# A change to a kernel

A Trainium2 kernel in Tile. Each change is traced through the code before it is run; then its result is given, and at the end why.

## The inputs

From the reference program:

~~~python
D_MODEL = 2048
BATCH = 1
SEQ = 256
DEPTH = 2
CHUNK = 64
Q_BLOCK = 128
N_A_LAYERS = DEPTH // 2
N_B_LAYERS = DEPTH - N_A_LAYERS
EPS = 1e-6
GLA_HEADS = 4
GLA_QK_DIM = D_MODEL // 2
GLA_V_DIM = D_MODEL
GLA_DK = GLA_QK_DIM // GLA_HEADS
GLA_DV = GLA_V_DIM // GLA_HEADS
GLA_GATE_RANK = 16
GLA_GATE_TAU = 16.0
GLA_IN_DIM = 2 * GLA_QK_DIM + 2 * GLA_V_DIM + GLA_GATE_RANK
SB_HEADS = 16
SB_HEAD_DIM = D_MODEL // SB_HEADS
SB_KV_HEADS = 4
SB_GROUP = SB_HEADS // SB_KV_HEADS
SB_KV_DIM = SB_KV_HEADS * SB_HEAD_DIM
D_FF = 4 * D_MODEL
kernel_name = "yoco_gla_stickbreaking_hybrid"
_first_inputs = setup_inputs
_narrow_inputs = setup_inputs
_drawn_inputs = setup_inputs
def setup_inputs(seed: int = 0) -> dict:
    key = jax.random.key(seed)
    ks = jax.random.split(key, 16)
    def nrm(k, shape, fan_in):
        return jax.random.normal(k, shape, jnp.float32) * (fan_in ** -0.5)
    def gain(k, shape):
        return 1.0 + 0.01 * jax.random.normal(k, shape, jnp.float32)
    return {
        "x": jax.random.normal(ks[0], (BATCH, SEQ, D_MODEL), jnp.float32),
        "norm1_g": gain(ks[1], (DEPTH, D_MODEL)),
        "norm2_g": gain(ks[2], (DEPTH, D_MODEL)),
        "gla_w_in": nrm(ks[3], (N_A_LAYERS, D_MODEL, GLA_IN_DIM), D_MODEL),
        "gla_w_gate_up": nrm(ks[4], (N_A_LAYERS, GLA_GATE_RANK, GLA_QK_DIM), GLA_GATE_RANK),
        "gla_b_gate": 0.1 * jax.random.normal(ks[5], (N_A_LAYERS, GLA_QK_DIM), jnp.float32),
        "gla_head_g": gain(ks[6], (N_A_LAYERS, GLA_DV)),
        "gla_w_out": nrm(ks[7], (N_A_LAYERS, GLA_V_DIM, D_MODEL), GLA_V_DIM),
        "kv_norm_g": gain(ks[8], (D_MODEL,)),
        "kv_w": nrm(ks[9], (D_MODEL, 2 * SB_KV_DIM), D_MODEL),
        "sb_w_q": nrm(ks[10], (N_B_LAYERS, D_MODEL, SB_HEADS * SB_HEAD_DIM), D_MODEL),
        "sb_w_out": nrm(ks[11], (N_B_LAYERS, SB_HEADS * SB_HEAD_DIM, D_MODEL), SB_HEADS * SB_HEAD_DIM),
        "mlp_w_up": nrm(ks[12], (DEPTH, D_MODEL, D_FF), D_MODEL),
        "mlp_w_down": nrm(ks[13], (DEPTH, D_FF, D_MODEL), D_FF),
        "final_g": gain(ks[14], (D_MODEL,)),
    }
def setup_inputs(seed=0):
    import zlib
    import numpy as np
    out = dict(_first_inputs(seed))
    spreads = {}
    factors = {'norm1_g': 4.491, 'norm2_g': 5.073, 'gla_head_g': 8.0, 'kv_norm_g': 8.0, 'final_g': 5.561}
    for name, (base, spread) in spreads.items():
        noise = np.random.default_rng([zlib.crc32(name.encode()), seed]).standard_normal(out[name].shape)
        drawn = base * np.exp(spread * noise) if base else spread * noise
        out[name] = __import__('jax').numpy.asarray(drawn.astype(out[name].dtype))
    for name, factor in factors.items():
        out[name] = (out[name] * factor).astype(out[name].dtype)
    return out
def setup_inputs(seed=0):
    out = dict(_narrow_inputs(seed))
    wider = {'norm2_g': 4.46, 'gla_head_g': 4.25, 'kv_norm_g': 9.81, 'final_g': 6.28}
    for name, times in wider.items():
        mean = out[name].mean()
        out[name] = (mean + times * (out[name] - mean)).astype(out[name].dtype)
    return out
def setup_inputs(seed=0):
    import zlib
    import numpy as np
    out = dict(_drawn_inputs(seed))
    spreads = {}
    factors = {}
    for name, (base, spread) in spreads.items():
        noise = np.random.default_rng([zlib.crc32(name.encode()), seed]).standard_normal(out[name].shape)
        drawn = base * np.exp(spread * noise) if base else spread * noise
        out[name] = __import__('jax').numpy.asarray(drawn.astype(out[name].dtype))
    for name, factor in factors.items():
        out[name] = (out[name] * factor).astype(out[name].dtype)
    return out
~~~

## The kernel

This version passes the check below.

~~~python
import math
from contextlib import ExitStack
import concourse.bass as bass
import concourse.tile as tile
from concourse import mybir
from concourse._compat import with_exitstack
F32 = mybir.dt.float32
F32R = mybir.dt.float32r
U32 = mybir.dt.uint32
AF = mybir.ActivationFunctionType
ALU = mybir.AluOpType
AX = mybir.AxisListType
P = 128
D = 2048
KT = D // P
T = 256
NT = T // P
FF = 8192
NQ = FF // D
CH = 512
NCH = D // CH
EPS = 1e-6
GLA_H = 4
DK = 256
DV = 512
TAU = 16.0
LEVELS = (64, 32, 16, 8, 4, 2, 1)
KVH = 4
GRP = 4
HD = 128
@with_exitstack
def yoco_kernel(ctx: ExitStack, tc: tile.TileContext, a: dict):
    nc = tc.nc
    V, S, PE = nc.vector, nc.scalar, nc.tensor
    S.preload_act_table_set("natural_log_exp_and_others")
    const = ctx.enter_context(tc.tile_pool(name="const", bufs=1))
    actp = ctx.enter_context(tc.tile_pool(name="actp", bufs=2))
    wraw = ctx.enter_context(tc.tile_pool(name="wraw", bufs=3))
    wsp = ctx.enter_context(tc.tile_pool(name="wsp", bufs=3))
    tmp = ctx.enter_context(tc.tile_pool(name="tmp", bufs=12))
    half = ctx.enter_context(tc.tile_pool(name="half", bufs=4))
    stat = ctx.enter_context(tc.tile_pool(name="stat", bufs=3))
    psB = ctx.enter_context(tc.tile_pool(name="psB", bufs=2, space=bass.MemoryType.PSUM))
    psA = ctx.enter_context(tc.tile_pool(name="psA", bufs=4, space=bass.MemoryType.PSUM))
    psM = ctx.enter_context(tc.tile_pool(name="psM", bufs=2, space=bass.MemoryType.PSUM))
    def t512(name, dt=F32):
        return tmp.tile([P, 512], dt, tag="t512", name=name)
    def t256(name):
        return half.tile([P, T], F32, tag="t256", name=name)
    def psm(name):
        return psM.tile([P, 512], F32, tag="psM", name=name)
    def act_tile(name, pool=None):
        return (pool or actp).tile([P, KT, 2 * T], F32R, tag="act", name=name)
    pending = []
    given = [0]
    def pump(n=1):
        for _ in range(n):
            while pending:
                try:
                    next(pending[0])
                    break
                except StopIteration:
                    pending.pop(0)
    def drain(n=None):
        while pending and (n is None or given[0] - len(pending) < n):
            pump()
    def give(gen):
        given[0] += 1
        pending.append(gen)
    def out_order(w):
        return [w[c, i] for c in (0, 1) for i in range(3)] + [w[c, 3] for c in (0, 1)] + \
            [w[c, i] for c in (2, 3) for i in range(4)]
    def mlp_order(up, down):
        r = []
        for q in range(NQ):
            r += [up[q * KT + f] for f in range(KT)]
            r += [down[q, c, i] for c in range(NCH) for i in range(4)]
        return r
    plan = []
    for hd in range(GLA_H):
        plan += [a["w_q"][2 * hd], a["w_q"][2 * hd + 1], a["w_k"][2 * hd], a["w_k"][2 * hd + 1]]
        if hd == 0:
            plan.append(a["w_a"])
        plan += [a["w_v"][hd, i] for i in range(4)] + [a["w_r"][hd, i] for i in range(4)]
    plan += out_order(a["w_out"])
    plan += mlp_order(a["w_up0"], a["w_down0"])
    plan += [a["w_sk"][n] for n in range(KVH)] + [a["w_sv"][0, i] for i in range(4)]
    plan += [a["w_sq"][f] for f in range(KT)]
    plan += out_order(a["w_so"])
    plan += mlp_order(a["w_up1"], a["w_down1"])
    state = {"n": 0, "raw": None, "place": None}
    ready = []
    def prefetch():
        i = state["n"]
        if i == 2 * len(plan):
            return
        state["n"] += 1
        if i % 2 == 0:
            raw = wraw.tile([P, 2048], F32, tag="raw", name="raw")
            if i < 4:
                for j in range(2):
                    nc.sync.dma_start(raw[:, j * 1024:(j + 1) * 1024], plan[i // 2][:, j * 1024:(j + 1) * 1024])
            else:
                nc.sync.dma_start(raw, plan[i // 2])
            state["raw"] = raw
        part = state["raw"][:, (i % 2) * 1024:(i % 2 + 1) * 1024]
        if state["place"] is None:
            wh = wsp.tile([P, 1024], F32R, tag="wh", name="wh")
            wl = wsp.tile([P, 1024], F32R, tag="wl", name="wl")
        else:
            wh, wl = state["place"].pop(0)
        S.copy(wh, part)
        V.tensor_tensor(wl, part, wh.bitcast(F32), op=ALU.subtract)
        ready.append((wh, wl))
    def next_half():
        while len(ready) < 3:
            n = len(ready)
            prefetch()
            if len(ready) == n:
                break
        return ready.pop(0)
    def unit_t(act, name, steps=1):
        ps = psB.tile([P, 512], F32, tag="psB", name=name)
        for kt in range(KT):
            if kt % 8 == 0:
                wh, wl = next_half()
            o = (kt % 8) * P
            first, last = kt == 0, kt == KT - 1
            def high():
                PE.matmul(ps, wh[:, o:o + P], act[:, kt, :], start=first, stop=last)
            def low():
                PE.matmul(ps[:, 0:T], wl[:, o:o + P], act[:, kt, 0:T], start=False, stop=False)
            if first:
                high()
                low()
            else:
                low()
                high()
            if kt % 8 == 7:
                pump(steps)
        return ps
    def joined(ps, out, rows=P):
        lo = t256("lo")
        S.copy(lo[0:rows], ps[0:rows, T:2 * T])
        V.tensor_tensor(out, ps[0:rows, 0:T], lo[0:rows], op=ALU.add)
    def banks(name):
        return [psA.tile([P, 512], F32, tag="psA", name=f"{name}{t}") for t in range(NT)]
    def half_n(pss, act, kt0, part, tiles=range(NT)):
        wh, wl = part
        for k in range(2):
            kt = kt0 + k
            o = k * CH
            for t in tiles:
                xh = act[:, kt, t * P:(t + 1) * P]
                xl = act[:, kt, T + t * P:T + (t + 1) * P]
                PE.matmul(pss[t], xh, wh[:, o:o + CH], start=kt == 0, stop=False)
                PE.matmul(pss[t], xl, wh[:, o:o + CH], start=False, stop=False)
                PE.matmul(pss[t], xh, wl[:, o:o + CH], start=False, stop=kt == KT - 1)
    def unit_n(pss, act, kg, steps=1):
        for i in range(2):
            half_n(pss, act, 4 * kg + 2 * i, next_half())
            pump(steps)
    def chunk_n(act, name):
        pss = banks(name)
        for kg in range(4):
            unit_n(pss, act, kg)
        return pss
    def rsqrt(u, out):
        n = u.shape[1]
        y = stat.tile([P, n], F32, tag=f"rs_y{n}", name="rs_y")
        z = stat.tile([P, n], F32, tag=f"rs_z{n}", name="rs_z")
        S.activation(y, u, AF.Ln)
        S.activation(y, y, AF.Exp, scale=-0.5)
        V.tensor_tensor(z, y, y, op=ALU.mult)
        V.tensor_tensor(z, z, u, op=ALU.mult)
        V.tensor_scalar(z, z, -0.5, 1.5, op0=ALU.mult, op1=ALU.add)
        V.tensor_tensor(out, y, z, op=ALU.mult)
    ident = const.tile([P, P], F32, name="ident")
    ones = const.tile([P, P], F32, name="ones")
    upper = const.tile([P, P], F32, name="upper")
    sbias = const.tile([P, P], F32, name="sbias")
    gains = const.tile([P, 5, KT], F32, name="gains")
    bgate = const.tile([P, 8], F32, name="bgate")
    gla = ExitStack()
    glap = gla.enter_context(tc.tile_pool(name="glap", bufs=1))
    lmask = glap.tile([P, len(LEVELS) * 64], F32, name="lmask")
    wgate = glap.tile([16, 1024], F32, name="wgate")
    headg = glap.tile([P, DV], F32, name="headg")
    scanm = glap.tile([P, 2 * T], F32, name="scanm")
    alow = glap.tile([16, T], F32, name="alow")
    def g512(kind, bufs, name):
        return glap.tile([P, 512], F32, tag=kind, name=name, bufs=bufs)
    h = const.tile([P, NT, D], F32, name="h")
    G_N1A, G_N2A, G_KV, G_N1B, G_N2B = range(5)
    nc.scalar.dma_start(gains, a["gains"])
    xg = act_tile("xg")
    xr = actp.tile([P, KT, T], F32, tag="act", name="xr")
    for j in range(4):
        nc.scalar.dma_start(xr[:, 4 * j:4 * j + 4], a["xT"][:, 4 * j:4 * j + 4])
    def split_in(kt):
        g = gains[:, G_N1A, kt:kt + 1]
        hi = xg[:, kt, 0:T]
        if kt % 4 == 1:
            V.tensor_scalar(hi, xr[:, kt], g, None, op0=ALU.mult)
        elif kt % 4 == 3:
            nc.gpsimd.tensor_scalar(hi, xr[:, kt], g, None, op0=ALU.mult)
        else:
            S.activation(hi, xr[:, kt], AF.Copy, scale=g)
        V.scalar_tensor_tensor(xg[:, kt, T:2 * T], xr[:, kt], g, hi.bitcast(F32), op0=ALU.mult, op1=ALU.subtract)
    prefetch()
    for kt in range(8):
        split_in(kt)
    prefetch()
    for kt in range(8, KT):
        split_in(kt)
    for t in range(NT):
        nc.scalar.dma_start(h[:, t], a["x"][t * P:(t + 1) * P])
    V.memset(ones, 1.0)
    V.memset(scanm, 1.0)
    V.memset(scanm.rearrange("p (a t) -> p a t", t=P)[:, :, 0:1], 0.0)
    nc.gpsimd.dma_start(ident, a["ident"])
    nc.gpsimd.dma_start(wgate, a["w_gate"])
    nc.gpsimd.dma_start(bgate, a["b_gate"])
    nc.gpsimd.dma_start(lmask, a["lmask"])
    nc.gpsimd.dma_start(headg, a["head_g"].partition_broadcast(P))
    nc.gpsimd.dma_start(upper, a["upper"])
    nc.gpsimd.dma_start(sbias, a["sbias"])
    def squares(ssq, c, tiles=range(NT)):
        for t in tiles:
            junk = t512("junk")
            S.activation(junk, h[:, t, c * CH:(c + 1) * CH], AF.Square, accum_out=ssq[:, t, c:c + 1])
    def rstd_of(ssq, out, n=NT):
        u = stat.tile([P, n], F32, tag=f"u{n}", name="u")
        V.reduce_sum(u, ssq, axis=AX.X)
        V.tensor_scalar(u, u, 1.0 / D, EPS, op0=ALU.mult, op1=ALU.add)
        rsqrt(u, out)
    def spread(col, out, scale):
        ps = psm("spread")
        for t in range(NT):
            dg = half.tile([P, P], F32, tag="dg", name="dg", bufs=2)
            V.tensor_scalar(dg, ident, col[:, t:t + 1], scale, op0=ALU.mult, op1=ALU.mult)
            PE.matmul(ps[:, t * P:(t + 1) * P], ones, dg, start=t == 0, stop=t == NT - 1,
                      skip_group_check=True)
        V.tensor_copy(out, ps[:, 0:T])
    def feed(c, targets):
        for j2 in range(2):
            ps = psm("tr")
            for j in range(2):
                f = c * 4 + j2 * 2 + j
                for t in range(NT):
                    PE.transpose(ps[:, j * T + t * P:j * T + (t + 1) * P], h[:, t, f * P:(f + 1) * P], ident)
            for j in range(2):
                f = c * 4 + j2 * 2 + j
                src = ps[:, j * T:(j + 1) * T]
                for act, gi in targets:
                    g = gains[:, gi, f:f + 1]
                    S.activation(act[:, f, 0:T], src, AF.Copy, scale=g)
                    V.scalar_tensor_tensor(act[:, f, T:2 * T], src, g, act[:, f, 0:T].bitcast(F32),
                                           op0=ALU.mult, op1=ALU.subtract)
    rstd0 = stat.tile([P, NT], F32, tag="rstd", name="rstd0")
    nrstd0 = stat.tile([P, NT], F32, tag="nrstd", name="nrstd0")
    rq2 = stat.tile([P, NT], F32, tag="rq2", name="rq2")
    rbc0 = const.tile([P, T], F32, tag="rbc", name="rbc0")
    def first_rstd():
        ssq0 = stat.tile([P, NT, NCH], F32, tag="ssq", name="ssq0")
        for c in range(NCH):
            squares(ssq0, c)
            yield
        rstd_of(ssq0, rstd0)
        V.tensor_tensor(rq2, rstd0, rstd0, op=ALU.mult)
        V.tensor_scalar(nrstd0, rstd0, -1.0, None, op0=ALU.mult)
        yield
        spread(rstd0, rbc0, 1.0)
    oT = act_tile("oT")
    def scores(hd, qT, kT, st, sx):
        cum = g512("cum", 2, "cum")
        ab = t512("ab")
        mn = t512("mn")
        psg = psm("gate")
        for f in range(2):
            ft = 2 * hd + f
            PE.matmul(psg[:, f * T:(f + 1) * T], wgate[:, ft * P:(ft + 1) * P], alow,
                      start=f == 0, stop=f == 1, skip_group_check=True)
        for f in range(2):
            ft = 2 * hd + f
            sl = slice(f * T, (f + 1) * T)
            S.activation(ab[:, sl], psg[:, sl], AF.Abs, bias=bgate[:, ft:ft + 1])
            V.tensor_scalar(mn[:, sl], psg[:, sl], bgate[:, ft:ft + 1], 0.0, op0=ALU.add, op1=ALU.min)
        yield
        S.activation(ab, ab, AF.Exp, scale=-1.0)
        S.activation(ab, ab, AF.Ln, bias=1.0)
        V.tensor_tensor(mn, mn, ab, op=ALU.subtract)
        yield
        V.tensor_tensor_scan(cum, scanm, mn, 0.0, op0=ALU.mult, op1=ALU.add)
        yield
        cumv = cum.rearrange("p (f t) -> p f t", f=2)
        e = t512("e0").rearrange("p (f t) -> p f t", f=2)
        V.tensor_tensor(e[:, :, 0:P], cumv[:, :, P - 1:P].broadcast_to([P, 2, P]), cumv[:, :, 0:P], op=ALU.subtract)
        V.tensor_copy(e[:, :, P:T], cumv[:, :, P:T])
        S.activation(e, e, AF.Exp, scale=1.0 / TAU)
        V.tensor_tensor(e[:, :, 0:P], e[:, :, 0:P], kT[:, :, 0:P], op=ALU.mult)
        V.tensor_tensor(e[:, :, P:T], e[:, :, P:T], qT[:, :, P:T], op=ALU.mult)
        yield
        psx = psm("cross")
        for i in range(3):
            for f in range(2):
                if i < 2:
                    lhs, rhs = kT[:, f, i * P:(i + 1) * P], qT[:, f, i * P:(i + 1) * P]
                else:
                    lhs, rhs = e[:, f, 0:P], e[:, f, P:T]
                PE.matmul(psx[:, i * P:(i + 1) * P], lhs, rhs, start=i == 0 and f == 0, stop=i == 2 and f == 1,
                          skip_group_check=True)
        for t in range(NT):
            V.tensor_tensor(st[t], psx[:, t * P:(t + 1) * P], ident, op=ALU.mult)
        S.copy(sx, psx[:, 2 * P:3 * P])
        yield
        for lv, s in enumerate(LEVELS):
            if lv % 4 == 0:
                ps = psm("lev").rearrange("p (l t c) -> p l t c", l=4, t=NT)
            n = min(4, len(LEVELS) - lv // 4 * 4)
            e = t512("e")
            ev = e.rearrange("p (a w s) -> p a w s", w=2, s=s)
            cv = cum.rearrange("p (a w s) -> p a w s", w=2, s=s)
            qv = qT.rearrange("p f t -> p (f t)").rearrange("p (a w s) -> p a w s", w=2, s=s)
            kv = kT.rearrange("p f t -> p (f t)").rearrange("p (a w s) -> p a w s", w=2, s=s)
            ref = cv[:, :, 0, s - 1:s].broadcast_to([P, 256 // s, s])
            V.tensor_tensor(ev[:, :, 0], ref, cv[:, :, 0], op=ALU.subtract)
            V.tensor_tensor(ev[:, :, 1], cv[:, :, 1], ref, op=ALU.subtract)
            S.activation(e, e, AF.Exp, scale=1.0 / TAU)
            V.tensor_tensor(ev[:, :, 0], ev[:, :, 0], kv[:, :, 0], op=ALU.mult)
            V.tensor_tensor(ev[:, :, 1], ev[:, :, 1], qv[:, :, 1], op=ALU.mult)
            for t in range(NT):
                for f in range(2):
                    et = e[:, f * T + t * P:f * T + (t + 1) * P]
                    PE.matmul(ps[:, lv % 4, t], et, et.rearrange("p (a w s) -> p a w s", w=2, s=s)[:, :, 1],
                              start=lv % 4 == 0 and t == 0 and f == 0, stop=lv % 4 == n - 1 and t == 1 and f == 1,
                              skip_group_check=True)
            yield
            if lv % 4 == n - 1:
                for l in range(n):
                    r = LEVELS[lv - n + 1 + l]
                    m = lmask[:, (lv - n + 1 + l) * 64:(lv - n + 2 + l) * 64].bitcast(U32)
                    for t in range(NT):
                        V.copy_predicated(st[t].rearrange("p (a w s) -> p a w s", w=2, s=r)[:, :, 1],
                                          m.rearrange("p (a s) -> p a s", s=r),
                                          ps[:, l, t].rearrange("p (a s) -> p a s", s=r))
                yield
    def outputs(hd, st, sx, vv, gs):
        for t in range(NT):
            po = psm("o")
            if t == 0:
                PE.matmul(po, st[0], vv[0], start=True, stop=True)
            else:
                PE.matmul(po, sx, vv[0], start=True, stop=False)
                PE.matmul(po, st[1], vv[1], start=False, stop=True)
            junk = t512("junk")
            so = stat.tile([P, 1], F32, tag="so", name="so")
            S.activation(junk, po, AF.Square, accum_out=so)
            yield
            V.tensor_scalar(so, so, rstd0[:, t:t + 1], 1.0 / DV, op0=ALU.mult, op1=ALU.mult)
            V.tensor_scalar(so, so, rstd0[:, t:t + 1], EPS, op0=ALU.mult, op1=ALU.add)
            fo = stat.tile([P, 1], F32, tag="fo", name="fo")
            rsqrt(so, fo)
            V.tensor_tensor(fo, fo, rstd0[:, t:t + 1], op=ALU.mult)
            V.scalar_tensor_tensor(gs[t], po, fo, gs[t], op0=ALU.mult, op1=ALU.mult)
            yield
        for j2 in range(2):
            ps = psm("otr")
            for j in range(2):
                for t in range(NT):
                    c = (j2 * 2 + j) * P
                    PE.transpose(ps[:, j * T + t * P:j * T + (t + 1) * P], gs[t][:, c:c + P], ident)
            f = hd * 4 + j2 * 2
            pv = ps.rearrange("p (j t) -> p j t", j=2)
            S.copy(oT[:, f:f + 2, 0:T], pv)
            V.tensor_tensor(oT[:, f:f + 2, T:2 * T], pv, oT[:, f:f + 2, 0:T].bitcast(F32), op=ALU.subtract)
            yield
    give(first_rstd())
    for hd in range(GLA_H):
        qT = g512("qk", 4, "qT").rearrange("p (f t) -> p f t", f=2)
        kT = g512("qk", 4, "kT").rearrange("p (f t) -> p f t", f=2)
        for dst in (qT, kT):
            for f in range(2):
                joined(unit_t(xg, "qk"), dst[:, f])
        if hd == 0:
            ps = unit_t(xg, "alow")
            drain()
            araw = t256("araw")
            joined(ps, araw[0:16], rows=16)
            V.tensor_tensor(alow, araw[0:16], rbc0[0:16], op=ALU.mult)
        st = [half.tile([P, P], F32, tag=f"st{t}", name=f"st{t}", bufs=2) for t in range(NT)]
        sx = half.tile([P, P], F32, tag="sx", name="sx", bufs=2)
        give(scores(hd, qT, kT, st, sx))
        ps = chunk_n(xg, "v")
        vv = [g512("vv", 2, f"v{t}") for t in range(NT)]
        for t in range(NT):
            V.tensor_scalar(vv[t], ps[t], rq2[:, t:t + 1], DK ** -0.5, op0=ALU.mult, op1=ALU.mult)
        ps = chunk_n(xg, "r")
        gs = [g512("gs", 3, f"gs{t}") for t in range(NT)]
        for t in range(NT):
            m = t512("m")
            l = t512("l")
            S.activation(m, ps[t], AF.Relu, scale=nrstd0[:, t:t + 1])
            S.activation(l, ps[t], AF.Abs, scale=rstd0[:, t:t + 1])
            S.activation(l, l, AF.Exp, scale=-1.0)
            S.activation(l, l, AF.Ln, bias=1.0)
            V.tensor_tensor(l, l, m, op=ALU.add)
            S.activation(l, l, AF.Exp, scale=-1.0)
            V.scalar_tensor_tensor(gs[t], ps[t], rstd0[:, t:t + 1], headg, op0=ALU.mult, op1=ALU.mult)
            V.tensor_tensor(gs[t], gs[t], l, op=ALU.mult)
        give(outputs(hd, st, sx, vv, gs))
    def out_proj(act, targets, ssq):
        def finish(c, ps):
            for t in range(NT):
                hc = h[:, t, c * CH:(c + 1) * CH]
                V.tensor_tensor(hc, ps[t], hc, op=ALU.add)
            feed(c, targets)
            squares(ssq, c)
        first = [banks("op") for _ in range(2)]
        for pss in first:
            for kg in range(3):
                drain(given[0] - 3 + kg)
                unit_n(pss, act, kg, 2)
        drain()
        for c, pss in enumerate(first):
            unit_n(pss, act, 3)
            finish(c, pss)
        for c in range(2, NCH):
            finish(c, chunk_n(act, "op"))
    def mlp(act, rstd2, ssq, after, last=None):
        for q in range(NQ):
            hT = act_tile("hT", actc if q % 2 else actp)
            for f in range(KT):
                ps = unit_t(act, "up")
                s = t256("s")
                joined(ps, s)
                y = t256("y")
                V.scalar_tensor_tensor(y, s, 0.0, s, op0=ALU.max, op1=ALU.mult)
                S.copy(hT[:, f, 0:T], y)
                V.tensor_tensor(hT[:, f, T:2 * T], y, hT[:, f, 0:T].bitcast(F32), op=ALU.subtract)
            for c in range(NCH):
                if q == NQ - 1 and c == NCH - 1 and last is not None:
                    last(hT)
                    return
                ps = chunk_n(hT, "dn")
                for t in range(NT):
                    hc = h[:, t, c * CH:(c + 1) * CH]
                    V.scalar_tensor_tensor(hc, ps[t], rstd2[:, t:t + 1], hc, op0=ALU.mult, op1=ALU.add)
                if q == NQ - 1:
                    squares(ssq, c)
                    after(c)
    def stats(name):
        return stat.tile([P, NT, NCH], F32, tag="ssq", name=name)
    def squared_rstd(ssq, name):
        r = stat.tile([P, NT], F32, tag="rstd", name=name)
        rstd_of(ssq, r)
        r2 = stat.tile([P, NT], F32, tag="rstd2", name=name + "2")
        V.tensor_tensor(r2, r, r, op=ALU.mult)
        return r, r2
    ssq = stats("ssq1")
    xm = act_tile("xm")
    out_proj(oT, [(xm, G_N2A)], ssq)
    _, r2 = squared_rstd(ssq, "rstd1")
    gla.close()
    actc = ctx.enter_context(tc.tile_pool(name="actc", bufs=1))
    ssq = stats("ssq2")
    holder = {}
    def feed_attention(c):
        if c == 0:
            holder["kv"] = act_tile("xkv")
            holder["q"] = act_tile("xq")
        feed(c, [(holder["kv"], G_KV), (holder["q"], G_N1B)])
    mlp(xm, r2, ssq, feed_attention)
    xkv, xq = holder["kv"], holder["q"]
    rstd, _ = squared_rstd(ssq, "rstd2")
    rbc = const.tile([P, T], F32, tag="rbc", name="rbc1")
    spread(rstd, rbc, HD ** -0.5)
    kTs = []
    for n in range(KVH):
        kn = const.tile([P, T], F32, name=f"kn{n}")
        joined(unit_t(xkv, "sk"), kn)
        kTs.append(kn)
    ps = chunk_n(xkv, "sv")
    vs = [const.tile([P, 512], F32, name=f"vs{t}") for t in range(NT)]
    for t in range(NT):
        V.tensor_scalar(vs[t], ps[t], rstd[:, t:t + 1], None, op0=ALU.mult)
    oT2 = act_tile("oT2", actc)
    bias4 = sbias.rearrange("p (o t) -> p o t", o=1).broadcast_to([P, GRP, P])
    def sticks(n, qs):
        for qt in range(NT):
            ws = []
            prev = None
            for kt in range(qt, -1, -1):
                pz = psm("z")
                PE.matmul(pz, kTs[n][:, kt * P:(kt + 1) * P], qs[qt], start=True, stop=True)
                rk = rstd[:, kt:kt + 1]
                z = t512("z")
                if kt == qt:
                    V.scalar_tensor_tensor(z.rearrange("p (g t) -> p g t", g=GRP),
                                           pz.rearrange("p (g t) -> p g t", g=GRP), rk, bias4,
                                           op0=ALU.mult, op1=ALU.add)
                else:
                    S.activation(z, pz, AF.Copy, scale=rk)
                yield
                ab = t512("ab")
                sp = t512("sp")
                S.activation(ab, z, AF.Abs)
                S.activation(ab, ab, AF.Exp, scale=-1.0)
                S.activation(ab, ab, AF.Ln, bias=1.0)
                S.activation(sp, z, AF.Relu)
                V.tensor_tensor(sp, sp, ab, op=ALU.add)
                yield
                pt = psm("tail")
                PE.matmul(pt, upper, sp, start=True, stop=prev is None)
                if prev is not None:
                    PE.matmul(pt, ones, prev, start=False, stop=True)
                V.tensor_tensor(z, z, pt, op=ALU.subtract)
                S.activation(z, z, AF.Exp)
                ws.append((kt, z))
                prev = sp
                yield
            po = psm("ao")
            for i, (kt, w) in enumerate(ws):
                PE.matmul(po, vs[kt][:, n * HD:(n + 1) * HD], w, start=i == 0, stop=i == len(ws) - 1)
            pv = po.rearrange("p (g t) -> p g t", g=GRP)
            dst = oT2[:, n * GRP:(n + 1) * GRP, qt * P:(qt + 1) * P]
            S.copy(dst, pv)
            V.tensor_tensor(oT2[:, n * GRP:(n + 1) * GRP, T + qt * P:T + (qt + 1) * P], pv, dst.bitcast(F32),
                            op=ALU.subtract)
            yield
    for n in range(KVH):
        qs = [t512(f"q{t}") for t in range(NT)]
        for g in range(GRP):
            ps = unit_t(xq, "sq", 2)
            s = t256("s")
            joined(ps, s)
            for t in range(NT):
                V.tensor_tensor(qs[t][:, g * P:(g + 1) * P], s[:, t * P:(t + 1) * P],
                                rbc[:, t * P:(t + 1) * P], op=ALU.mult)
        give(sticks(n, qs))
    ssq = stats("ssq3")
    xm2 = act_tile("xm2")
    out_proj(oT2, [(xm2, G_N2B)], ssq)
    _, r2 = squared_rstd(ssq, "rstd3")
    ssq = stats("ssq4")
    def scale_out(c):
        if c == 0:
            fg = actp.tile([P, D], F32, tag="act", name="fg")
            nc.gpsimd.dma_start(fg, a["final_g"].partition_broadcast(P))
            holder["fg"] = fg
        for t in range(NT):
            hc = h[:, t, c * CH:(c + 1) * CH]
            V.tensor_tensor(hc, hc, holder["fg"][:, c * CH:(c + 1) * CH], op=ALU.mult)
    mlp(xm2, r2, ssq, scale_out)
    rstd, _ = squared_rstd(ssq, "rstd4")
    for c in range(NCH):
        for t in range(NT):
            hc = h[:, t, c * CH:(c + 1) * CH]
            if t == 0:
                V.tensor_scalar(hc, hc, rstd[:, t:t + 1], None, op0=ALU.mult)
            else:
                S.activation(hc, hc, AF.Copy, scale=rstd[:, t:t + 1])
            nc.sync.dma_start(a["out"][t * P:(t + 1) * P, c * CH:(c + 1) * CH], hc)
def _stationary(w):
    import numpy as np
    k, f = w.shape
    return np.ascontiguousarray(
        w.reshape(k // P, P, f // P, P).transpose(2, 1, 0, 3).reshape(f // P, P, k)
    )
def _moving(w):
    import numpy as np
    k, f = w.shape
    return np.ascontiguousarray(
        w.reshape(k // 512, 4, P, f // CH, CH).transpose(3, 0, 2, 1, 4).reshape(f // CH, k // 512, P, 4 * CH)
    )
def _lay_out(i):
    import numpy as np
    r = {}
    x = np.ascontiguousarray(i["x"][0])
    r["x"] = x
    r["xT"] = np.ascontiguousarray(x.T.reshape(KT, P, T).transpose(1, 0, 2))
    w_in = i["gla_w_in"][0]
    r["w_q"] = _stationary(w_in[:, 0:1024])
    r["w_k"] = _stationary(w_in[:, 1024:2048])
    r["w_v"] = _moving(w_in[:, 2048:4096])
    r["w_r"] = _moving(w_in[:, 4096:6144])
    wide = np.zeros((D, P), np.float32)
    wide[:, 0:16] = w_in[:, 6144:6160]
    r["w_a"] = _stationary(wide)[0]
    r["w_gate"] = np.ascontiguousarray(i["gla_w_gate_up"][0])
    r["b_gate"] = np.ascontiguousarray(i["gla_b_gate"][0].reshape(8, P).T)
    r["head_g"] = np.ascontiguousarray(i["gla_head_g"][0])
    r["w_out"] = _moving(i["gla_w_out"][0])
    r["w_sk"] = _stationary(i["kv_w"][:, 0:512])
    r["w_sv"] = _moving(i["kv_w"][:, 512:1024])
    r["w_sq"] = _stationary(i["sb_w_q"][0])
    r["w_so"] = _moving(i["sb_w_out"][0])
    for n in range(2):
        r[f"w_up{n}"] = _stationary(i["mlp_w_up"][n])
        r[f"w_down{n}"] = np.stack([_moving(i["mlp_w_down"][n][q * D:(q + 1) * D]) for q in range(NQ)])
    g = [i["norm1_g"][0], i["norm2_g"][0], i["kv_norm_g"], i["norm1_g"][1], i["norm2_g"][1]]
    r["gains"] = np.ascontiguousarray(np.stack(g).reshape(5, KT, P).transpose(2, 0, 1))
    r["final_g"] = np.ascontiguousarray(i["final_g"])
    r["ident"] = np.eye(P, dtype=np.float32)
    at = np.arange(P)
    j, q = at[:, None], at[None, :]
    r["upper"] = (j >= q).astype(np.float32)
    r["sbias"] = np.where(j < q, 0.0, -1e30).astype(np.float32)
    lm = []
    for s in LEVELS:
        second = at[at // s % 2 == 1][None, :]
        lm.append((j // (2 * s) == second // (2 * s)) & (j // s % 2 == 0))
    r["lmask"] = np.concatenate(lm, 1).astype(np.float32)
    return r
def kernel(**inputs):
    import numpy as np
    import concourse.bacc as bacc
    from concourse.bass_utils import run_bass_kernel_spmd
    nc = bacc.Bacc("TRN2", target_bir_lowering=False, num_devices=1)
    arrays, args = {}, {}
    for name, arr in _lay_out({k: np.asarray(v) for k, v in inputs.items()}).items():
        arrays[f"in_{name}"] = arr
        args[name] = nc.dram_tensor(f"in_{name}", arr.shape, mybir.dt.from_np(arr.dtype), kind="ExternalInput").ap()
    args["out"] = nc.dram_tensor("out_0", (T, D), F32, kind="ExternalOutput").ap()
    with tile.TileContext(nc) as tc:
        yoco_kernel(tc, args)
    r = run_bass_kernel_spmd(nc, [arrays], core_ids=[0])
    return r.results[0]["out_0"].reshape(1, T, D)
~~~

## The check

Each version is built for the chip and then run in the instruction-level simulator with its race detector on. The run must end, and the outputs must be finite and agree with the reference within bounds. A version can fail by a data race, a semaphore race, a deadlock, NaN or inf, wrong values, a read of memory that it has not written, or a refusal by the build. The simulator fills memory that was never written with NaN and refuses most reads of bytes that still belong to an earlier tile. Tile gives a tile its slot at its first write; tiles of one tag take their slots in the order in which the code first writes them, while other ready work may be reordered; a deadlock over slots is found when the kernel is built. The race detector takes semaphore waits and drains, with what follows from them, as order. Queue order serves between TensorE's matmuls and transposes, except in the row-tile case below; on another engine it does not order a compute instruction's write after an earlier compute instruction's read, whatever the distance. It also counts as data races, when nothing orders them, two engines on one PSUM bank and 32-partition quadrant, reads included; two matmuls from different row tiles of one tiling mode into one bank and quadrant; and two Pool instructions in which different Q7 cores both read or both write the same 16 partitions, the cores being counted from each operand's start partition. A wait on an engine's compute instruction covers its earlier compute instructions. Most reads of SBUF or PSUM bytes last written under another tensor's name are refused, padding included.

## Change 1, to the kernel above

~~~diff
--- before.py
+++ after.py
@@ -6,6 +6,7 @@
 from concourse._compat import with_exitstack
 F32 = mybir.dt.float32
 F32R = mybir.dt.float32r
+U8 = mybir.dt.uint8
 U32 = mybir.dt.uint32
 AF = mybir.ActivationFunctionType
 ALU = mybir.AluOpType
@@ -78,39 +79,46 @@
         return r
     plan = []
     for hd in range(GLA_H):
-        plan += [a["w_q"][2 * hd], a["w_q"][2 * hd + 1], a["w_k"][2 * hd], a["w_k"][2 * hd + 1]]
+        qk = [a["w_q"][2 * hd], a["w_q"][2 * hd + 1], a["w_k"][2 * hd], a["w_k"][2 * hd + 1]]
         if hd == 0:
-            plan.append(a["w_a"])
-        plan += [a["w_v"][hd, i] for i in range(4)] + [a["w_r"][hd, i] for i in range(4)]
+            plan += [w[hd, i] for i in range(4) for w in (a["w_v"], a["w_r"])] + qk + [a["w_a"]]
+        else:
+            plan += qk + [w[hd, i] for w in (a["w_v"], a["w_r"]) for i in range(4)]
     plan += out_order(a["w_out"])
     plan += mlp_order(a["w_up0"], a["w_down0"])
     plan += [a["w_sk"][n] for n in range(KVH)] + [a["w_sv"][0, i] for i in range(4)]
     plan += [a["w_sq"][f] for f in range(KT)]
     plan += out_order(a["w_so"])
     plan += mlp_order(a["w_up1"], a["w_down1"])
-    state = {"n": 0, "raw": None, "place": None}
+    state = {"n": 0}
     ready = []
+    before, between = {}, {}
     def prefetch():
         i = state["n"]
         if i == 2 * len(plan):
             return
         state["n"] += 1
         if i % 2 == 0:
+            for todo in before.pop(i // 2, []):
+                todo()
             raw = wraw.tile([P, 2048], F32, tag="raw", name="raw")
-            if i < 4:
-                for j in range(2):
-                    nc.sync.dma_start(raw[:, j * 1024:(j + 1) * 1024], plan[i // 2][:, j * 1024:(j + 1) * 1024])
-            else:
-                nc.sync.dma_start(raw, plan[i // 2])
+            for lo, hi in ((0, 512), (512, 1024), (1024, 2048)) if i == 0 else ((0, 2048),):
+                nc.sync.dma_start(raw[:, lo:hi], plan[i // 2][:, lo:hi])
+                for todo in between.pop((i, hi), []):
+                    todo()
             state["raw"] = raw
         part = state["raw"][:, (i % 2) * 1024:(i % 2 + 1) * 1024]
-        if state["place"] is None:
+        last = i - 2 * len(plan) + 8
+        if last < 0:
             wh = wsp.tile([P, 1024], F32R, tag="wh", name="wh")
             wl = wsp.tile([P, 1024], F32R, tag="wl", name="wl")
         else:
-            wh, wl = state["place"].pop(0)
-        S.copy(wh, part)
-        V.tensor_tensor(wl, part, wh.bitcast(F32), op=ALU.subtract)
+            if last == 0:
+                state["stay"] = [act_tile(n).rearrange("p k t -> p (k t)") for n in ("stay_h", "stay_l")]
+            wh, wl = [b[:, last * 1024:(last + 1) * 1024] for b in state["stay"]]
+        for lo, hi in ((0, 512), (512, 1024)) if i == 0 else ((0, 1024),):
+            S.copy(wh[:, lo:hi], part[:, lo:hi])
+            V.tensor_tensor(wl[:, lo:hi], part[:, lo:hi], wh[:, lo:hi].bitcast(F32), op=ALU.subtract)
         ready.append((wh, wl))
     def next_half():
         while len(ready) < 3:
@@ -177,7 +185,8 @@
         V.tensor_tensor(out, y, z, op=ALU.mult)
     ident = const.tile([P, P], F32, name="ident")
     ones = const.tile([P, P], F32, name="ones")
-    upper = const.tile([P, P], F32, name="upper")
+    ones_r = const.tile([P, P], F32R, name="ones_r")
+    upper = const.tile([P, P], F32R, name="upper")
     sbias = const.tile([P, P], F32, name="sbias")
     gains = const.tile([P, 5, KT], F32, name="gains")
     bgate = const.tile([P, 8], F32, name="bgate")
@@ -186,45 +195,47 @@
     lmask = glap.tile([P, len(LEVELS) * 64], F32, name="lmask")
     wgate = glap.tile([16, 1024], F32, name="wgate")
     headg = glap.tile([P, DV], F32, name="headg")
-    scanm = glap.tile([P, 2 * T], F32, name="scanm")
+    scanm = glap.tile([P, 2 * T], U8, name="scanm")
     alow = glap.tile([16, T], F32, name="alow")
     def g512(kind, bufs, name):
         return glap.tile([P, 512], F32, tag=kind, name=name, bufs=bufs)
     h = const.tile([P, NT, D], F32, name="h")
     G_N1A, G_N2A, G_KV, G_N1B, G_N2B = range(5)
-    nc.scalar.dma_start(gains, a["gains"])
     xg = act_tile("xg")
     xr = actp.tile([P, KT, T], F32, tag="act", name="xr")
-    for j in range(4):
-        nc.scalar.dma_start(xr[:, 4 * j:4 * j + 4], a["xT"][:, 4 * j:4 * j + 4])
-    def split_in(kt):
-        g = gains[:, G_N1A, kt:kt + 1]
-        hi = xg[:, kt, 0:T]
-        if kt % 4 == 1:
-            V.tensor_scalar(hi, xr[:, kt], g, None, op0=ALU.mult)
-        elif kt % 4 == 3:
-            nc.gpsimd.tensor_scalar(hi, xr[:, kt], g, None, op0=ALU.mult)
-        else:
-            S.activation(hi, xr[:, kt], AF.Copy, scale=g)
-        V.scalar_tensor_tensor(xg[:, kt, T:2 * T], xr[:, kt], g, hi.bitcast(F32), op0=ALU.mult, op1=ALU.subtract)
-    prefetch()
-    for kt in range(8):
-        split_in(kt)
-    prefetch()
-    for kt in range(8, KT):
-        split_in(kt)
-    for t in range(NT):
-        nc.scalar.dma_start(h[:, t], a["x"][t * P:(t + 1) * P])
+    def take_in(lo, hi):
+        nc.sync.dma_start(xr[:, lo:hi], a["xT"][:, lo:hi])
+        for kt in range(lo, hi):
+            g = gains[:, G_N1A, kt:kt + 1]
+            top = xg[:, kt, 0:T]
+            if kt < 4 and kt % 2:
+                V.tensor_scalar(top, xr[:, kt], g, None, op0=ALU.mult)
+            else:
+                S.activation(top, xr[:, kt], AF.Copy, scale=g)
+            V.scalar_tensor_tensor(xg[:, kt, T:2 * T], xr[:, kt], g, top.bitcast(F32), op0=ALU.mult, op1=ALU.subtract)
+    def constants():
+        nc.sync.dma_start(ident, a["ident"])
+        nc.sync.dma_start(wgate, a["w_gate"])
+        nc.sync.dma_start(bgate, a["b_gate"])
+        nc.sync.dma_start(headg, a["head_g"].partition_broadcast(P))
+        nc.sync.dma_start(lmask, a["lmask"])
+        nc.sync.dma_start(sbias, a["sbias"])
+        up = half.tile([P, P], F32, tag="dg", name="up", bufs=2)
+        nc.sync.dma_start(up, a["upper"])
+        V.tensor_copy(upper, up)
+        V.tensor_copy(ones_r, ones)
+    nc.sync.dma_start(gains, a["gains"])
     V.memset(ones, 1.0)
-    V.memset(scanm, 1.0)
-    V.memset(scanm.rearrange("p (a t) -> p a t", t=P)[:, :, 0:1], 0.0)
-    nc.gpsimd.dma_start(ident, a["ident"])
-    nc.gpsimd.dma_start(wgate, a["w_gate"])
-    nc.gpsimd.dma_start(bgate, a["b_gate"])
-    nc.gpsimd.dma_start(lmask, a["lmask"])
-    nc.gpsimd.dma_start(headg, a["head_g"].partition_broadcast(P))
-    nc.gpsimd.dma_start(upper, a["upper"])
-    nc.gpsimd.dma_start(sbias, a["sbias"])
+    V.memset(scanm, 1)
+    V.memset(scanm.rearrange("p (a t) -> p a t", t=P)[:, :, 0:1], 0)
+    before[0] = [lambda: take_in(0, 2)]
+    between[0, 512] = [lambda: take_in(2, 4)]
+    before[2] = [lambda: take_in(4, 8)]
+    before[3] = [lambda: take_in(8, 12)]
+    before[4] = [lambda: take_in(12, 16)]
+    before[5] = [lambda: nc.sync.dma_start(h[:, 0], a["x"][0:P])]
+    before[6] = [lambda: nc.sync.dma_start(h[:, 1], a["x"][P:2 * P])]
+    before[7] = [constants, lambda: give(first_rstd())]
     def squares(ssq, c, tiles=range(NT)):
         for t in tiles:
             junk = t512("junk")
@@ -273,7 +284,7 @@
         spread(rstd0, rbc0, 1.0)
     oT = act_tile("oT")
     def scores(hd, qT, kT, st, sx):
-        cum = g512("cum", 2, "cum")
+        cum = g512("cum", 1, "cum")
         ab = t512("ab")
         mn = t512("mn")
         psg = psm("gate")
@@ -375,39 +386,53 @@
             S.copy(oT[:, f:f + 2, 0:T], pv)
             V.tensor_tensor(oT[:, f:f + 2, T:2 * T], pv, oT[:, f:f + 2, 0:T].bitcast(F32), op=ALU.subtract)
             yield
-    give(first_rstd())
-    for hd in range(GLA_H):
+    def values(pss):
+        vv = [g512("vv", 3, f"v{t}") for t in range(NT)]
+        for t in range(NT):
+            V.tensor_scalar(vv[t], pss[t], rq2[:, t:t + 1], DK ** -0.5, op0=ALU.mult, op1=ALU.mult)
+        return vv
+    def gates(pss):
+        gs = [g512("gs", 4, f"gs{t}") for t in range(NT)]
+        for t in range(NT):
+            m = t512("m")
+            l = t512("l")
+            S.activation(m, pss[t], AF.Relu, scale=nrstd0[:, t:t + 1])
+            S.activation(l, pss[t], AF.Abs, scale=rstd0[:, t:t + 1])
+            S.activation(l, l, AF.Exp, scale=-1.0)
+            S.activation(l, l, AF.Ln, bias=1.0)
+            V.tensor_tensor(l, l, m, op=ALU.add)
+            S.activation(l, l, AF.Exp, scale=-1.0)
+            V.scalar_tensor_tensor(gs[t], pss[t], rstd0[:, t:t + 1], headg, op0=ALU.mult, op1=ALU.mult)
+            V.tensor_tensor(gs[t], gs[t], l, op=ALU.mult)
+        return gs
+    def queries_keys():
         qT = g512("qk", 4, "qT").rearrange("p (f t) -> p f t", f=2)
         kT = g512("qk", 4, "kT").rearrange("p (f t) -> p f t", f=2)
         for dst in (qT, kT):
             for f in range(2):
                 joined(unit_t(xg, "qk"), dst[:, f])
-        if hd == 0:
-            ps = unit_t(xg, "alow")
-            drain()
-            araw = t256("araw")
-            joined(ps, araw[0:16], rows=16)
-            V.tensor_tensor(alow, araw[0:16], rbc0[0:16], op=ALU.mult)
+        return qT, kT
+    for hd in range(GLA_H):
         st = [half.tile([P, P], F32, tag=f"st{t}", name=f"st{t}", bufs=2) for t in range(NT)]
         sx = half.tile([P, P], F32, tag="sx", name="sx", bufs=2)
-        give(scores(hd, qT, kT, st, sx))
-        ps = chunk_n(xg, "v")
-        vv = [g512("vv", 2, f"v{t}") for t in range(NT)]
-        for t in range(NT):
-            V.tensor_scalar(vv[t], ps[t], rq2[:, t:t + 1], DK ** -0.5, op0=ALU.mult, op1=ALU.mult)
-        ps = chunk_n(xg, "r")
-        gs = [g512("gs", 3, f"gs{t}") for t in range(NT)]
-        for t in range(NT):
-            m = t512("m")
-            l = t512("l")
-            S.activation(m, ps[t], AF.Relu, scale=nrstd0[:, t:t + 1])
-            S.activation(l, ps[t], AF.Abs, scale=rstd0[:, t:t + 1])
-            S.activation(l, l, AF.Exp, scale=-1.0)
-            S.activation(l, l, AF.Ln, bias=1.0)
-            V.tensor_tensor(l, l, m, op=ALU.add)
-            S.activation(l, l, AF.Exp, scale=-1.0)
-            V.scalar_tensor_tensor(gs[t], ps[t], rstd0[:, t:t + 1], headg, op0=ALU.mult, op1=ALU.mult)
-            V.tensor_tensor(gs[t], gs[t], l, op=ALU.mult)
+        if hd == 0:
+            pv, pr = banks("v"), banks("r")
+            for kg in range(4):
+                unit_n(pv, xg, kg)
+                unit_n(pr, xg, kg)
+            drain()
+            vv = values(pv)
+            gs = gates(pr)
+            qT, kT = queries_keys()
+            araw = t256("araw")
+            joined(unit_t(xg, "alow"), araw[0:16], rows=16)
+            V.tensor_tensor(alow, araw[0:16], rbc0[0:16], op=ALU.mult)
+            give(scores(hd, qT, kT, st, sx))
+        else:
+            qT, kT = queries_keys()
+            give(scores(hd, qT, kT, st, sx))
+            vv = values(chunk_n(xg, "v"))
+            gs = gates(chunk_n(xg, "r"))
         give(outputs(hd, st, sx, vv, gs))
     def out_proj(act, targets, ssq):
         def finish(c, ps):
@@ -475,13 +500,14 @@
     rstd, _ = squared_rstd(ssq, "rstd2")
     rbc = const.tile([P, T], F32, tag="rbc", name="rbc1")
     spread(rstd, rbc, HD ** -0.5)
+    kvs = const.tile([P, 2048], F32, tag="kvs", name="kvs")
     kTs = []
     for n in range(KVH):
-        kn = const.tile([P, T], F32, name=f"kn{n}")
+        kn = kvs[:, n * T:(n + 1) * T]
         joined(unit_t(xkv, "sk"), kn)
         kTs.append(kn)
     ps = chunk_n(xkv, "sv")
-    vs = [const.tile([P, 512], F32, name=f"vs{t}") for t in range(NT)]
+    vs = [kvs[:, 1024 + t * 512:1536 + t * 512] for t in range(NT)]
     for t in range(NT):
         V.tensor_scalar(vs[t], ps[t], rstd[:, t:t + 1], None, op0=ALU.mult)
     oT2 = act_tile("oT2", actc)
@@ -509,15 +535,20 @@
                 S.activation(ab, ab, AF.Ln, bias=1.0)
                 S.activation(sp, z, AF.Relu)
                 V.tensor_tensor(sp, sp, ab, op=ALU.add)
+                hi, lo = t512("sp_h", F32R), t512("sp_l", F32R)
+                S.copy(hi, sp)
+                V.tensor_tensor(lo, sp, hi.bitcast(F32), op=ALU.subtract)
                 yield
                 pt = psm("tail")
-                PE.matmul(pt, upper, sp, start=True, stop=prev is None)
+                PE.matmul(pt, upper, hi, start=True, stop=False)
+                PE.matmul(pt, upper, lo, start=False, stop=prev is None)
                 if prev is not None:
-                    PE.matmul(pt, ones, prev, start=False, stop=True)
+                    PE.matmul(pt, ones_r, prev[0], start=False, stop=False)
+                    PE.matmul(pt, ones_r, prev[1], start=False, stop=True)
                 V.tensor_tensor(z, z, pt, op=ALU.subtract)
                 S.activation(z, z, AF.Exp)
                 ws.append((kt, z))
-                prev = sp
+                prev = hi, lo
                 yield
             po = psm("ao")
             for i, (kt, w) in enumerate(ws):
@@ -543,24 +574,34 @@
     out_proj(oT2, [(xm2, G_N2B)], ssq)
     _, r2 = squared_rstd(ssq, "rstd3")
     ssq = stats("ssq4")
-    def scale_out(c):
+    def scale_out(c, tiles=range(NT)):
         if c == 0:
-            fg = actp.tile([P, D], F32, tag="act", name="fg")
-            nc.gpsimd.dma_start(fg, a["final_g"].partition_broadcast(P))
+            fg = const.tile([P, D], F32, tag="kvs", name="fg")
+            nc.sync.dma_start(fg, a["final_g"].partition_broadcast(P))
             holder["fg"] = fg
-        for t in range(NT):
+        for t in tiles:
             hc = h[:, t, c * CH:(c + 1) * CH]
             V.tensor_tensor(hc, hc, holder["fg"][:, c * CH:(c + 1) * CH], op=ALU.mult)
-    mlp(xm2, r2, ssq, scale_out)
-    rstd, _ = squared_rstd(ssq, "rstd4")
-    for c in range(NCH):
+    def last(hT):
+        pss = banks("dn")
+        parts = [next_half() for _ in range(8)]
         for t in range(NT):
-            hc = h[:, t, c * CH:(c + 1) * CH]
-            if t == 0:
-                V.tensor_scalar(hc, hc, rstd[:, t:t + 1], None, op0=ALU.mult)
-            else:
-                S.activation(hc, hc, AF.Copy, scale=rstd[:, t:t + 1])
-            nc.sync.dma_start(a["out"][t * P:(t + 1) * P, c * CH:(c + 1) * CH], hc)
+            for i, part in enumerate(parts):
+                half_n(pss, hT, 2 * i, part, (t,))
+            hc = h[:, t, 3 * CH:4 * CH]
+            V.scalar_tensor_tensor(hc, pss[t], r2[:, t:t + 1], hc, op0=ALU.mult, op1=ALU.add)
+            squares(ssq, 3, (t,))
+            scale_out(3, (t,))
+            rt = stat.tile([P, 1], F32, tag="rlast", name="rlast")
+            rstd_of(ssq[:, t, :], rt, 1)
+            for c in range(NCH):
+                hc = h[:, t, c * CH:(c + 1) * CH]
+                if c % 4 != 2:
+                    V.tensor_scalar(hc, hc, rt, None, op0=ALU.mult)
+                else:
+                    S.activation(hc, hc, AF.Copy, scale=rt)
+                nc.sync.dma_start(a["out"][t * P:(t + 1) * P, c * CH:(c + 1) * CH], hc)
+    mlp(xm2, r2, ssq, scale_out, last)
 def _stationary(w):
     import numpy as np
     k, f = w.shape
~~~

### Trace

1. Hunks in order.
   - A `U8` dtype is added.
   - `plan` for hd 0 becomes w_v/w_r alternating, then q, k, w_a.
   - `prefetch` gains `before`/`between` callbacks, a three-way split of the first load, and a `stay` pair of "act" tiles for the last 8 halves.
   - `upper` becomes F32R, `ones_r` is new and `scanm` is U8.
   - Input loads move into `take_in` and `constants` on `nc.sync`; the Pool work goes.
   - `cum` goes from 2 to 1 buffers, `vv` from 2 to 3, `gs` from 3 to 4. Head 0 computes v and r first.
   - kn/vs become slices of `kvs`, and `fg` shares that tag.
   - `sticks` splits `sp` into F32R `hi`, `lo`.
   - `last` replaces the final chunk and the output loop.

2. Weight order. Head 0 runs `unit_n(pv, xg, kg)` then `unit_n(pr, xg, kg)`, eating w_v[0,kg] (two halves) then w_r[0,kg], which is the new plan order. `queries_keys` then takes q0, q1, k0, k1, and `unit_t(xg, "alow")` takes w_a. Heads 1 to 3 take qk, v, r, as planned. Every block meets its own consumer.

3. Is `xg` written before it is read? The first `next_half` prefetches i=0,1,2. `before[0]` writes kt 0-1, and `between[0, 512]` fires after the load whose hi is 512 and writes kt 2-3. Call 3 prefetches i=4 and runs `take_in(4, 8)`; kt 4 is first read at half 4 (call 5). Call 5 prefetches i=6 for kt 8-11, first read at half 8. Call 7 prefetches i=8 for kt 12-15, first read at half 12. `gains` is loaded ahead of all of them. Every write precedes its read in the code, so Tile sees the dependency.

4. Constants. i=10 and 12 load `h`; i=14 (call 13 of 16) runs `constants`, then gives `first_rstd`, whose `squares` reads `h`. `ident` is written before `spread` reads it. `drain()` ends the generator before `values` reads `rq2` and `gates` reads `nrstd0` and `headg`. `bgate`, `wgate` and `lmask` are first used in `scores`, given later. `ones` is memset before `V.tensor_copy(ones_r, ones)`. The callbacks name `first_rstd` and `half` only when called, after both exist.

5. `scanm` as U8. `V.memset(scanm, 1)` and the strided zero memset fill all 512 bytes. The scan reads it as a stream beside fp32 `mn`; the Trainium skill says VectorE computes in FP32 and converts integer operands, so 0 and 1 arrive exactly. The output `cum` stays F32. No printed line shows a builder rule against mixed input dtypes, so a small doubt remains.

6. `vv` with 3 slots: do writes outrun readers? `scores` has 5 + 7 + 2 = 14 yields and `outputs` has 6. In head 1, `queries_keys` pumps 8 and `chunk_n(xg, "v")` pumps 8, 16 in all: scores(0) ends at pump 15 and outputs(0) reaches its second yield at 16. Only its t=0 is then traced. `values` for head 1 puts v0 in the third slot, while v1 needs v0 of head 0, still read by `PE.matmul(po, sx, vv[0], ...)` at pump 17. That looks like a slot deadlock.

7. Following that wait: the t=1 matmul needs `sx`, `st[1]`, head 0's `vv` and a psM bank, all from earlier work. The r matmuls before it on TensorE need two psA banks; v(1) holds two of four and the other two are free. Their first half was already in `ready`, since the 3-deep queue leaves two halves prefetched. Nothing on that path waits for v1, so v1 merely starts late and there is no cycle. At head 2, `chunk_n` v brings outputs(1) to its sixth yield before `values`. At head 3, outputs(2) has also traced its matmuls by then.

8. `gs`, 4 slots: head 1's pair joins head 0's pair; head 2 begins after outputs(0) is fully traced. `qk` has 4 slots: head 2's write needs head 0's pair, whose `scores` is complete. `cum`, 1 slot: it is written inside generators that run one after another. In `out_proj`, given is 9; on entry scores(3) and outputs(3) are pending, so 7 are complete, covering heads 0-2 for kg 0-2, and `drain()` covers kg 3.

9. `sticks` and the 12 "t512" slots. At the last allocation (qt=1, kt=0) the live tiles are the next head's two `q`, z1, hi1, lo1, z0, ab, sp, hi, lo: 10. The old `q` pair was last read by the `pz` matmul. A generator has 11 yields against 16 pumps per head, so generators do not pile up. It fits.

10. Arithmetic there: `upper` and `ones_r` hold 0 and 1, exact in F32R; hi+lo restores sp as the weight split does. Both operands of each matmul are F32R. The group has `start=True` only on its first matmul, and `stop` lands on the last in both branches. Values hold.

11. `stay`: two full "act" slots, 8 × 1024 fp32 each, so `last` 0..7 fits. They are first written when i = 2·len−8, prefetched during chunk c=2 of q=3. actp then holds xm2 (last read by q=3's up projection) and q=2's hT, both finished; q=3's hT lies in `actc`. `fg` no longer competes, as it takes "kvs", last read in `sticks`.

12. `last`: eight `next_half` calls drain the plan exactly, the break serving the end. `half_n(..., (t,))` starts at kt 0 and stops at kt 15 per bank. `squares(ssq, 3, (t,))` precedes `scale_out(3, (t,))`, so the statistic uses unscaled h; columns 0-2 were done in `mlp`. `ssq[:, t, :]` is [P, 4] reduced to u [P, 1]. Every column of each t is scaled, then stored.

13. Space in bytes per partition:
   - const: 5·512 + 320 + 32 + 16384 + 1024 + 8192 = 28512
   - actp 65536, wraw 24576, wsp 24576, tmp 24576
   - half 8192
   - stat: 14 tags × 96 = 1344
   - glap: 1792 + 4096 + 2048 + 512 + 1024 + 2048 + 8192 + 6144 + 8192 = 34048

   The total is 211360, under about 208 KiB (about 212,800). `actc` (32768) later replaces glap and is smaller. PSUM stays 2+4+2 banks; head 0's pv and pr fill psA's four.

14. Weighing: the riskiest new access is v1 of head 1 waiting on a matmul traced after it; it is closed because `PE.matmul(po, sx, vv[0], ...)` depends on nothing later. The U8 scan operand and the margin of about 1.5 KB are lesser risks. No certain fault was found, so a pass is forecast.

Verdict before the run: it passes the check (chance of passing: 85 in 100).

### Result

The version passed the check.

## Why change 1 passed

A near version read memory that it had not written, or went out of bounds:

~~~text
RuntimeError: Attempt to read data for sbuf tensor h_101 (id: 18) accessed memory that's uninitialized
~~~

From that version to this one:

~~~diff
--- before.py
+++ after.py
@@ -236,5 +236,5 @@
     before[5] = [lambda: nc.sync.dma_start(h[:, 0], a["x"][0:P])]
     before[6] = [lambda: nc.sync.dma_start(h[:, 1], a["x"][P:2 * P])]
-    before[7] = [constants]
+    before[7] = [constants, lambda: give(first_rstd())]
     def squares(ssq, c, tiles=range(NT)):
         for t in tiles:
@@ -413,5 +413,4 @@
                 joined(unit_t(xg, "qk"), dst[:, f])
         return qT, kT
-    give(first_rstd())
     for hd in range(GLA_H):
         st = [half.tile([P, P], F32, tag=f"st{t}", name=f"st{t}", bufs=2) for t in range(NT)]
~~~

The easiest place to break was the first read of `h`. The change delays its loads: `before[5]` and `before[6]` issue them only when `prefetch` reaches i = 10 and i = 12, the 9th and 11th calls of `next_half`. The reader is `squares` inside `first_rstd`, a generator that advances whenever `unit_n` calls `pump`.

`before[7] = [constants, lambda: give(first_rstd())]` queues that generator at i = 14, the 13th call. Its first `pump` comes after that half, so both loads of `h`, and `constants` with `ident` for `spread`, are already written in the code. `drain()` then finishes it before `values` and `gates` read `rq2` and `nrstd0`.

The near version called `give(first_rstd())` before the head loop. The `pump` after the first half then ran `squares(ssq0, 0)` with `prefetch` only at i = 2, and four pumps traced all four column chunks before any load of `h`. The message names `h_101` as uninitialized; the reading instruction is not named, and is likely the Square activation.

The deciding rule comes from the code and the message: a read traced before its write gets no dependency on it. In the kernel before the change, the loads of `h` stood ahead of `give(first_rstd())`.

On a chip. No chip run of this version is shown, and a pass in the simulator leaves that open.

The trace in hindsight. Step 4 decided it: it puts the loads of `h` at i = 10 and 12 and the `give` at call 13 of 16, with `drain()` ahead of the reads of `rq2`. Recounted, the 14 and 6 yields, the 16 pumps, the 12 `t512` slots and the 211360 bytes all hold. 

Step 14 named `v1` of head 1 as the riskiest access; the near version broke at `h`, which step 4 had closed. The pass settles, in the simulator only, the `U8` scan operand of step 5, and, when the kernel is built, the slot wait of steps 6 and 7. Step 5 rested partly on a guess, as no printed line shows the builder's rule on mixed scan dtypes.

To carry over. When input loads move into callbacks fired by a prefetch counter, find the counter value at which each load is traced, and check that a generator advanced by `pump` is queued only after the loads it reads.
